# Tensor-engine operand layout and product order: token order of the transposed mix activations, and matmul order in the FFN input and second-block output projections

A Trainium2 kernel in raw Bass, reviewed for correctness before it was run.

## The reference

~~~python
import math
import jax
import jax.numpy as jnp
from jax import lax
import numpy as np
import jax, jax.numpy as jnp
D_MODEL = 2048
BATCH = 1
SEQ = 256
DEPTH = 1
MLA_HEADS = 8
QK_NOPE = 128
QK_ROPE = 64
V_HEAD = 128
Q_LORA = 512
KV_LORA = 512
ROPE_THETA = 10000.0
Q_BLOCK = 128
GDN_HEADS = 8
GDN_DK = 128
GDN_DV = 128
CONV_WIDTH = 4
CHUNK = 64
GDN_QK = GDN_HEADS * GDN_DK
GDN_V = GDN_HEADS * GDN_DV
CONV_CH = 2 * GDN_QK + GDN_V
D_FF = ((8 * D_MODEL // 3 + 255) // 256) * 256
EPS = 1e-6
IN_SIZES = (Q_LORA, KV_LORA, QK_ROPE, GDN_QK, GDN_QK, GDN_V, GDN_V, GDN_HEADS, GDN_HEADS, 2 * D_MODEL)
IN_WIDTH = Q_LORA + KV_LORA + QK_ROPE + 2 * GDN_QK + 2 * GDN_V + 2 * GDN_HEADS + 2 * D_MODEL
def _rmsnorm(x, w):
    xf = x.astype(jnp.float32)
    y = xf * lax.rsqrt(jnp.mean(xf * xf, axis=-1, keepdims=True) + EPS)
    return (y * w.astype(jnp.float32)).astype(x.dtype)
def _split_cols(p):
    outs, off = [], 0
    for n in IN_SIZES:
        outs.append(p[..., off:off + n])
        off += n
    return outs
def _rope_tables(positions):
    inv_freq = 1.0 / (ROPE_THETA ** (jnp.arange(0, QK_ROPE, 2, dtype=jnp.float32) / QK_ROPE))
    ang = positions.astype(jnp.float32)[..., None] * inv_freq
    return jnp.cos(ang), jnp.sin(ang)
def _rope(x, cos, sin):
    xf = x.astype(jnp.float32)
    x1, x2 = jnp.split(xf, 2, axis=-1)
    return jnp.concatenate([x1 * cos - x2 * sin, x2 * cos + x1 * sin], axis=-1).astype(x.dtype)
def _mla_branch(c_q, c_kv, k_pe, q_norm, kv_norm, w_uq, w_ukv, cos, sin):
    B, T, _ = c_q.shape
    q = (_rmsnorm(c_q, q_norm) @ w_uq).reshape(B, T, MLA_HEADS, QK_NOPE + QK_ROPE)
    q_nope, q_pe = q[..., :QK_NOPE], q[..., QK_NOPE:]
    q_pe = _rope(q_pe, cos[:, :, None, :], sin[:, :, None, :])
    kv = (_rmsnorm(c_kv, kv_norm) @ w_ukv).reshape(B, T, MLA_HEADS, QK_NOPE + V_HEAD)
    k_nope, v = kv[..., :QK_NOPE], kv[..., QK_NOPE:]
    k_pe = _rope(k_pe, cos, sin)
    scale = (QK_NOPE + QK_ROPE) ** -0.5
    outs = []
    for i in range(T // Q_BLOCK):
        q0, k_end = i * Q_BLOCK, (i + 1) * Q_BLOCK
        s = (jnp.einsum('bqhd,bkhd->bhqk', q_nope[:, q0:k_end], k_nope[:, :k_end])
             + jnp.einsum('bqhr,bkr->bhqk', q_pe[:, q0:k_end], k_pe[:, :k_end]))
        s = s.astype(jnp.float32) * scale
        mask = jnp.arange(k_end)[None, :] <= (q0 + jnp.arange(Q_BLOCK))[:, None]
        p = jax.nn.softmax(jnp.where(mask, s, -jnp.inf), axis=-1).astype(v.dtype)
        outs.append(jnp.einsum('bhqk,bkhd->bqhd', p, v[:, :k_end]))
    return jnp.concatenate(outs, axis=1).reshape(B, T, MLA_HEADS * V_HEAD)
def _causal_conv_silu(u, w):
    kern = w[:, None, :].astype(u.dtype)
    y = lax.conv_general_dilated(u, kern, window_strides=(1,), padding=[(CONV_WIDTH - 1, 0)],
                                 dimension_numbers=('NWC', 'WIO', 'NWC'),
                                 feature_group_count=u.shape[-1])
    return jax.nn.silu(y)
def _l2norm(x):
    xf = x.astype(jnp.float32)
    return xf * lax.rsqrt(jnp.sum(xf * xf, axis=-1, keepdims=True) + EPS)
def _gated_delta_chunked(q, k, v, beta, g):
    B, T, H, DK = q.shape
    DV = v.shape[-1]
    N = T // CHUNK
    to_chunks = lambda a: a.reshape(B, N, CHUNK, H, -1).transpose(0, 3, 1, 2, 4)
    q, k, v = to_chunks(q), to_chunks(k), to_chunks(v)
    beta = beta.reshape(B, N, CHUNK, H).transpose(0, 3, 1, 2)
    g = g.reshape(B, N, CHUNK, H).transpose(0, 3, 1, 2)
    G = jnp.cumsum(g, axis=-1)
    idx = jnp.arange(CHUNK)
    lower = idx[:, None] >= idx[None, :]
    strict = idx[:, None] > idx[None, :]
    diff = G[..., :, None] - G[..., None, :]
    decay = jnp.where(lower, jnp.exp(jnp.where(lower, diff, 0.0)), 0.0)
    kb = k * beta[..., None]
    Lmat = jnp.where(strict, jnp.einsum('bhncd,bhnsd->bhncs', kb, k) * decay, 0.0)
    A = Lmat + jnp.eye(CHUNK, dtype=jnp.float32)
    rhs = jnp.concatenate([v * beta[..., None], kb * jnp.exp(G)[..., None]], axis=-1)
    sol = lax.linalg.triangular_solve(A, rhs, left_side=True, lower=True, unit_diagonal=True)
    u, w = sol[..., :DV], sol[..., DV:]
    attn = jnp.where(lower, jnp.einsum('bhncd,bhnsd->bhncs', q, k) * decay, 0.0)
    def step(S, inp):
        q_c, k_c, u_c, w_c, G_c, a_c = inp
        v_new = u_c - jnp.einsum('bhcd,bhde->bhce', w_c, S)
        o = (jnp.einsum('bhcd,bhde->bhce', q_c * jnp.exp(G_c)[..., None], S)
             + jnp.einsum('bhcs,bhse->bhce', a_c, v_new))
        G_last = G_c[..., -1]
        k_dec = k_c * jnp.exp(G_last[..., None] - G_c)[..., None]
        S = S * jnp.exp(G_last)[..., None, None] + jnp.einsum('bhcd,bhce->bhde', k_dec, v_new)
        return S, o
    xs = tuple(jnp.moveaxis(a, 2, 0) for a in (q, k, u, w, G, attn))
    S0 = jnp.zeros((B, H, DK, DV), jnp.float32)
    _, o = lax.scan(step, S0, xs)
    return o.transpose(1, 0, 3, 2, 4).reshape(B, T, H, DV)
def _gdn_branch(qkv, z, b_logit, a_logit, conv_w, A_log, dt_bias, gdn_norm):
    B, T, _ = qkv.shape
    dtype = qkv.dtype
    qkv = _causal_conv_silu(qkv, conv_w)
    q = _l2norm(qkv[..., :GDN_QK].reshape(B, T, GDN_HEADS, GDN_DK)) * (GDN_DK ** -0.5)
    k = _l2norm(qkv[..., GDN_QK:2 * GDN_QK].reshape(B, T, GDN_HEADS, GDN_DK))
    v = qkv[..., 2 * GDN_QK:].reshape(B, T, GDN_HEADS, GDN_DV).astype(jnp.float32)
    beta = jax.nn.sigmoid(b_logit.astype(jnp.float32))
    g = -jnp.exp(A_log.astype(jnp.float32)) * jax.nn.softplus(a_logit.astype(jnp.float32) + dt_bias.astype(jnp.float32))
    o = _gated_delta_chunked(q, k, v, beta, g)
    o = o * lax.rsqrt(jnp.mean(o * o, axis=-1, keepdims=True) + EPS) * gdn_norm.astype(jnp.float32)
    o = o * jax.nn.silu(z.reshape(B, T, GDN_HEADS, GDN_DV).astype(jnp.float32))
    return o.reshape(B, T, GDN_V).astype(dtype)
def first_inputs(seed: int = 0) -> dict:
    key = jax.random.key(seed)
    ks = jax.random.split(key, 24)
    L, D = DEPTH, D_MODEL
    f32 = jnp.float32
    def nrm(k, shape, fan_in, gain=1.0):
        return gain * fan_in ** -0.5 * jax.random.normal(k, shape, f32)
    def gain(k, shape):
        return 1.0 + 0.02 * jax.random.normal(k, shape, f32)
    x = jax.random.normal(ks[0], (BATCH, SEQ, D), f32)
    c = jax.random.normal(ks[1], (BATCH, D), f32)
    positions = (jnp.arange(SEQ, dtype=jnp.int32)[None, :]
                 + jax.random.randint(ks[2], (BATCH, 1), 0, 1024, dtype=jnp.int32))
    dt = jnp.exp(jax.random.uniform(ks[15], (L, GDN_HEADS), f32, math.log(1e-3), math.log(1e-1)))
    return {
        'x': x,
        'c': c,
        'positions': positions,
        'w_ada': nrm(ks[3], (L, D, 6 * D), D, 0.5),
        'b_ada': 0.01 * jax.random.normal(ks[4], (L, 6 * D), f32),
        'norm_mix': gain(ks[5], (L, D)),
        'norm_ffn': gain(ks[6], (L, D)),
        'w_in': nrm(ks[7], (L, D, IN_WIDTH), D),
        'q_a_norm': gain(ks[8], (L, Q_LORA)),
        'kv_a_norm': gain(ks[9], (L, KV_LORA)),
        'w_uq': nrm(ks[10], (L, Q_LORA, MLA_HEADS * (QK_NOPE + QK_ROPE)), Q_LORA),
        'w_ukv': nrm(ks[11], (L, KV_LORA, MLA_HEADS * (QK_NOPE + V_HEAD)), KV_LORA),
        'w_o_mla': nrm(ks[12], (L, MLA_HEADS * V_HEAD, D), MLA_HEADS * V_HEAD),
        'conv_w': nrm(ks[13], (L, CONV_WIDTH, CONV_CH), CONV_WIDTH),
        'A_log': jnp.log(jax.random.uniform(ks[14], (L, GDN_HEADS), f32, 1.0, 16.0)),
        'dt_bias': dt + jnp.log(-jnp.expm1(-dt)),
        'gdn_norm': gain(ks[16], (L, GDN_DV)),
        'w_o_gdn': nrm(ks[17], (L, GDN_V, D), GDN_V),
        'w_o': nrm(ks[18], (L, D, D), D),
        'w_gate_up': nrm(ks[19], (L, D, 2 * D_FF), D),
        'w_down': nrm(ks[20], (L, D_FF, D), D_FF),
        'final_norm': gain(ks[21], (D,)),
    }
def first_block(x, c, positions, w_ada, b_ada, norm_mix, norm_ffn, w_in, q_a_norm, kv_a_norm,
              w_uq, w_ukv, w_o_mla, conv_w, A_log, dt_bias, gdn_norm, w_o_gdn, w_o,
              w_gate_up, w_down, final_norm):
    cos, sin = _rope_tables(positions)
    c_act = jax.nn.silu(c)
    for l in range(DEPTH):
        mod = c_act @ w_ada[l] + b_ada[l]
        sh_a, sc_a, gt_a, sh_f, sc_f, gt_f = [m[:, None, :] for m in jnp.split(mod, 6, axis=-1)]
        h = _rmsnorm(x, norm_mix[l]) * (1.0 + sc_a) + sh_a
        p = h @ w_in[l]
        c_q, c_kv, k_pe, q_g, k_g, v_g, z, b_logit, a_logit, gate_logits = _split_cols(p)
        y_a = _mla_branch(c_q, c_kv, k_pe, q_a_norm[l], kv_a_norm[l], w_uq[l], w_ukv[l], cos, sin) @ w_o_mla[l]
        qkv = jnp.concatenate([q_g, k_g, v_g], axis=-1)
        y_b = _gdn_branch(qkv, z, b_logit, a_logit, conv_w[l], A_log[l], dt_bias[l], gdn_norm[l]) @ w_o_gdn[l]
        g_a, g_b = jnp.split(jax.nn.sigmoid(gate_logits), 2, axis=-1)
        mix = (g_a * y_a + g_b * y_b) @ w_o[l]
        x = x + gt_a * mix
        h = _rmsnorm(x, norm_ffn[l]) * (1.0 + sc_f) + sh_f
        gate, up = jnp.split(h @ w_gate_up[l], 2, axis=-1)
        x = x + gt_f * ((jax.nn.silu(gate) * up) @ w_down[l])
    return _rmsnorm(x, final_norm)
N_MIXERS = 3
EXPAND = 2
D_INNER = EXPAND * D_MODEL
CHUNK_2 = 128
A_GROUPS = 8
A_GROUP_DIM = D_INNER // A_GROUPS
B_GROUPS = 8
B_GROUP_DIM = D_INNER // B_GROUPS
POOL_WINDOWS = (2, 4, 8, 16)
C_GROUPS = len(POOL_WINDOWS)
C_GROUP_DIM = D_INNER // C_GROUPS
def _layers_of_kind(kind):
    return len(range(kind, DEPTH, N_MIXERS))
def rmsnorm(x, g):
    xf = x.astype(jnp.float32)
    y = xf * lax.rsqrt(jnp.mean(xf * xf, axis=-1, keepdims=True) + EPS)
    return (y * g.astype(jnp.float32)).astype(x.dtype)
def gmlp_mixer(h, w_in, v_gain, w_s, b_s):
    bsz, seq, _ = h.shape
    z = h @ w_in
    u, v, gate = jnp.split(z, 3, axis=-1)
    u = jax.nn.gelu(u)
    v = rmsnorm(jax.nn.gelu(v), v_gain)
    vc = v.reshape(bsz, seq // CHUNK_2, CHUNK_2, A_GROUPS, A_GROUP_DIM)
    sv = jnp.einsum('gpq,bnqgc->bnpgc', w_s, vc) + b_s.T[None, None, :, :, None]
    y = u * sv.reshape(bsz, seq, D_INNER)
    return y, gate
def fourier_mixer(h, w_in, w_mix):
    bsz, seq, _ = h.shape
    z = h @ w_in
    xb, gate = jnp.split(z, 2, axis=-1)
    xg = xb.reshape(bsz, seq, B_GROUPS, B_GROUP_DIM).astype(jnp.float32)
    f = jnp.fft.fft2(xg, axes=(1, 3), norm="ortho").real.astype(xb.dtype)
    y = jnp.einsum('bsgc,gcd->bsgd', f, w_mix).reshape(bsz, seq, D_INNER)
    return y, gate
def pool_mixer(h, w_in, w_mix, scale):
    bsz, seq, _ = h.shape
    z = h @ w_in
    xc, gate = jnp.split(z, 2, axis=-1)
    xg = xc.reshape(bsz, seq, C_GROUPS, C_GROUP_DIM)
    t = jnp.arange(seq)
    pooled = []
    for gi, w in enumerate(POOL_WINDOWS):
        xi = xg[:, :, gi, :].astype(jnp.float32)
        csum = jnp.pad(lax.cumsum(xi, axis=1), ((0, 0), (1, 0), (0, 0)))
        lo = jnp.clip(t - w // 2, 0, seq - 1)
        hi = jnp.clip(t + w - 1 - w // 2, 0, seq - 1)
        wsum = jnp.take(csum, hi + 1, axis=1) - jnp.take(csum, lo, axis=1)
        cnt = (hi - lo + 1).astype(jnp.float32)[None, :, None]
        pooled.append(wsum / cnt - xi)
    p = jnp.stack(pooled, axis=2).astype(xc.dtype)
    y = jnp.einsum('bsgc,gcd->bsgd', p, w_mix).reshape(bsz, seq, D_INNER) * scale
    return y, gate
def second_inputs(seed: int = 0) -> dict:
    key = jax.random.key(seed)
    ks = jax.random.split(key, 20)
    na, nb, nc = _layers_of_kind(0), _layers_of_kind(1), _layers_of_kind(2)
    f32 = jnp.float32
    nrm = lambda k, shape, s: jax.random.normal(k, shape, f32) * s
    din = D_MODEL ** -0.5
    dout = D_INNER ** -0.5
    return {
        "x": jax.random.normal(ks[0], (BATCH, SEQ, D_MODEL), f32),
        "a_norm": 1.0 + nrm(ks[1], (na, D_MODEL), 0.05),
        "a_w_in": nrm(ks[2], (na, D_MODEL, 3 * D_INNER), din),
        "a_v_gain": 1.0 + nrm(ks[3], (na, D_INNER), 0.05),
        "a_w_s": nrm(ks[4], (na, A_GROUPS, CHUNK_2, CHUNK_2), 0.5 * CHUNK_2 ** -0.5),
        "a_b_s": 1.0 + nrm(ks[5], (na, A_GROUPS, CHUNK_2), 0.1),
        "a_w_out": nrm(ks[6], (na, D_INNER, D_MODEL), dout),
        "b_norm": 1.0 + nrm(ks[7], (nb, D_MODEL), 0.05),
        "b_w_in": nrm(ks[8], (nb, D_MODEL, 2 * D_INNER), din),
        "b_w_mix": nrm(ks[9], (nb, B_GROUPS, B_GROUP_DIM, B_GROUP_DIM), B_GROUP_DIM ** -0.5),
        "b_w_out": nrm(ks[10], (nb, D_INNER, D_MODEL), dout),
        "c_norm": 1.0 + nrm(ks[11], (nc, D_MODEL), 0.05),
        "c_w_in": nrm(ks[12], (nc, D_MODEL, 2 * D_INNER), din),
        "c_w_mix": nrm(ks[13], (nc, C_GROUPS, C_GROUP_DIM, C_GROUP_DIM), C_GROUP_DIM ** -0.5),
        "c_scale": 1.0 + nrm(ks[14], (nc, D_INNER), 0.1),
        "c_w_out": nrm(ks[15], (nc, D_INNER, D_MODEL), dout),
        "final_norm": 1.0 + nrm(ks[16], (D_MODEL,), 0.05),
    }
def second_block(x, a_norm, a_w_in, a_v_gain, a_w_s, a_b_s, a_w_out,
              b_norm, b_w_in, b_w_mix, b_w_out,
              c_norm, c_w_in, c_w_mix, c_scale, c_w_out, final_norm):
    for i in range(DEPTH):
        kind, j = i % N_MIXERS, i // N_MIXERS
        if kind == 0:
            h = rmsnorm(x, a_norm[j])
            y, gate = gmlp_mixer(h, a_w_in[j], a_v_gain[j], a_w_s[j], a_b_s[j])
            w_out = a_w_out[j]
        elif kind == 1:
            h = rmsnorm(x, b_norm[j])
            y, gate = fourier_mixer(h, b_w_in[j], b_w_mix[j])
            w_out = b_w_out[j]
        else:
            h = rmsnorm(x, c_norm[j])
            y, gate = pool_mixer(h, c_w_in[j], c_w_mix[j], c_scale[j])
            w_out = c_w_out[j]
        x = x + (y * jax.nn.silu(gate)) @ w_out
    return rmsnorm(x, final_norm)
def setup_inputs(seed=0):
    out = dict(first_inputs(seed))
    for name, value in second_inputs(seed + 1).items():
        if name != "x":
            out[name + "_2"] = value
    return out
def reference(
    x, c, positions, w_ada, b_ada, norm_mix, norm_ffn, w_in, q_a_norm, kv_a_norm, w_uq, w_ukv,
    w_o_mla, conv_w, A_log, dt_bias, gdn_norm, w_o_gdn, w_o, w_gate_up, w_down, final_norm,
    a_norm_2, a_w_in_2, a_v_gain_2, a_w_s_2, a_b_s_2, a_w_out_2, b_norm_2, b_w_in_2, b_w_mix_2,
    b_w_out_2, c_norm_2, c_w_in_2, c_w_mix_2, c_scale_2, c_w_out_2, final_norm_2,
):
    x = first_block(
        x, c, positions, w_ada, b_ada, norm_mix, norm_ffn, w_in, q_a_norm, kv_a_norm, w_uq,
        w_ukv, w_o_mla, conv_w, A_log, dt_bias, gdn_norm, w_o_gdn, w_o, w_gate_up, w_down,
        final_norm,
    )
    return second_block(
        x, a_norm_2, a_w_in_2, a_v_gain_2, a_w_s_2, a_b_s_2, a_w_out_2, b_norm_2, b_w_in_2,
        b_w_mix_2, b_w_out_2, c_norm_2, c_w_in_2, c_w_mix_2, c_scale_2, c_w_out_2, final_norm_2,
    )
_drawn_inputs = setup_inputs
def setup_inputs(seed=0):
    import zlib
    import numpy as np
    out = dict(_drawn_inputs(seed))
    spreads = {}
    factors = {'b_ada': 5.264,
     'norm_mix': 8.0,
     'norm_ffn': 8.0,
     'q_a_norm': 8.0,
     'kv_a_norm': 8.0,
     'gdn_norm': 8.0,
     'a_v_gain_2': 6.228}
    for name, (base, spread) in spreads.items():
        noise = np.random.default_rng([zlib.crc32(name.encode()), seed]).standard_normal(out[name].shape)
        drawn = base * np.exp(spread * noise) if base else spread * noise
        out[name] = jnp.asarray(drawn.astype(out[name].dtype))
    for name, factor in factors.items():
        out[name] = (out[name] * factor).astype(out[name].dtype)
    return out
~~~

## The kernel before

This version passed the check below.

Parts that the change does not touch are left out, as marked.

~~~python
import numpy as np
import concourse.bass as bass
from concourse import mybir
F32 = mybir.dt.float32
FR = mybir.dt.float32r
I32 = mybir.dt.int32
ACT = mybir.ActivationFunctionType
ALU = mybir.AluOpType
AX = mybir.AxisListType.X
P = 128
T = 256
D = 2048
FF = 5632
DI = 4096
NH = 8
EPS = 1e-6
SCALE = 192.0 ** -0.5
KB = 256
C_ID, C_ONE, C_TRI, C_PAIR, C_OFF, C_CM, C_INV, C_BM, C_ID16, C_NH, C_END = 0, 128, 256, 384, 512, 640, 768, 800, 808, 1064, 1072
O_CQ, O_CKV, O_KPE, O_Q, O_K, O_V, O_Z, O_BA, O_GATE = 0, 512, 1024, 1088, 2112, 3136, 4160, 5184, 5200
def shape_constants():
    i = np.arange(P)
# ... lines 23 to 36 left out
class Sems(dict):
# ... lines 38 to 40 left out
    def __missing__(self, name):
        self[name] = self.nc.alloc_semaphore(name)
# ... lines 43 to 52 left out
PARTS = [(0, 4), (4, 8), (8, 11)]
EXTRA_A, EXTRA_R = (4, 5, 6, 7), (8, 9)
class Job:
    def __init__(self, name, c, loads, nkt, n, x, side="tok", step=4, lazy=False, own=False):
        self.name, self.c, self.loads, self.nkt, self.n = name, c, loads, nkt, n
        self.x, self.side, self.step, self.lazy, self.own = x, side, step, lazy, own
        self.end = None
        self.blocks, self.extra, self.early, self.pace = None, (), 0, None
def make_jobs(a):
    def plain(w, c0, n=512):
        return lambda t0, nkt, dst: [(dst, w.rearrange("(t p) n -> p t n", p=P)[:, t0:t0 + nkt, c0:c0 + n])]
    def rowpart(w, r0, c0):
        return lambda t0, nkt, dst: [(dst, w.rearrange("(t p) n -> p t n", p=P)[:, r0 + t0:r0 + t0 + nkt, c0:c0 + 512])]
    def ba(t0, nkt, dst):
        w = a["w_in"].rearrange("(t p) n -> p t n", p=P)
        return [(dst[:, :, 0:64], w[:, t0:t0 + nkt, O_KPE:O_KPE + 64]),
                (dst[:, :, 64:80], w[:, t0:t0 + nkt, O_BA:O_BA + 16])]
    def heads(w, per, h0, nh, o, n):
        def loads(t0, nkt, dst):
            v = w.rearrange("(t p) (h n) -> p t h n", p=P, n=per)
            return [(dst[:, k, :].rearrange("p (h n) -> p h n", n=n), v[:, t0 + k, h0:h0 + nh, o:o + n]) for k in range(nkt)]
# ... lines 74 to 122 left out
class Layout:
    def __init__(self, nc):
# ... lines 125 to 141 left out
        self.dram_l = nc.dram_tensor("gdn_l", (P, 256), F32).ap()
        self.dram_x = nc.dram_tensor("gdn_x", (2, P, 256), F32).ap()
# ... lines 144 to 149 left out
        self.bank = [nc.alloc_psum_tensor(f"bank{i}", [P, 512], F32)[:, :] for i in range(8)]
        C = self.CST
# ... lines 152 to 253 left out
CHUNKS = [s + 512 * c for c in range(4) for s in (2048, 0)]
CHUNKS += [s + 512 * c for c in range(4) for s in (8192, 6144)]
CHUNKS += [4096 + 512 * c for c in range(4)] + [10240 + 512 * c for c in range(4)]
CHUNK_OF = {c0 // P: i for i, c0 in enumerate(CHUNKS)}
# ... lines 258 to 261 left out
class Schedule:
# ... lines 263 to 314 left out
    def stage_next(self):
# ... lines 316 to 334 left out
        k0, k1 = (0, hk) if h == 0 else (hk, nkt)
        hid = len(self.halves)
        place = self.free_place(j)
        self.place.append(place)
# ... lines 339 to 341 left out
        self.put("split", hid)
        if h == 0 and nkt > 1:
            self.staged[1] = 1
        else:
            self.marks[("raw_free", self.raw_slot(i))] = ("lo", hid + 1)
            self.staged = [i + 1, 0]
            self.issue_loads()
# ... lines 349 to 351 left out
    def fill(self, most):
        for _ in range(most):
            if self.staged[0] == len(self.units):
                return
            u = self.units[self.staged[0]]
# ... lines 357 to 359 left out
    def mod_reduce(self, ci):
# ... lines 361 to 366 left out
        q = 1 - self.current
        while self.pending[q] in self.bg or (not 2 <= self.left <= min(5, self.total - 2) and not self.forced):
            yield
            q = 1 - self.current
        self.put("mod", ci, q)
        self.put("mod_e", ci, q)
        self.ga_busy[ci % 2] = False
        self.have.add(("mod", ci))
        yield
    def front(self, jobs):
# ... lines 377 to 385 left out
        for ci in range(2):
            for q in range(4):
                if ci == 0 and q == 3:
                    self.put("columns")
                self.front_unit()
# ... lines 391 to 398 left out
        for c in range(4):
# ... lines 400 to 422 left out
            self.front_halves(jobs[3], where[jobs[3].name])
        self.have |= {("mod", ci) for ci in range(8)} | {("ht", kt) for kt in range(16)}
    def front_unit(self):
        i = self.staged[0]
# ... lines 427 to 457 left out
    def settle(self, key):
        n = 0
        while key not in self.have:
# ... lines 461 to 463 left out
            assert n < 1000, key
        self.forced = False
    def need(self, j, kt, tt=1):
        x = j.x
        if x in ("h2", "h3"):
            return (x, kt, tt)
        if x in ("ht", "omla", "lat0", "lat1"):
            return (x, kt)
        if x == "mix":
            return ("hl", "mix", kt // 4, kt // 2 % 2)
        if x == "ogdn":
            return (x, 1, kt // 4)
# ... lines 476 to 488 left out
    def retire(self, j, pr):
# ... lines 490 to 493 left out
        else:
            for _ in r:
                assert False, j.name
    def run(self, j):
        if j.own:
# ... lines 499 to 525 left out
    def run_blocks(self, j):
        self.current = pr = 1 - self.current
        self.finish(self.pending[pr])
        self.left = self.total = sum(j.blocks)
        first, steps = self.used, 2 * self.total
        for n, size in enumerate(j.blocks):
            for tt in range(2):
                for hid in range(first, first + size):
                    self.fill(2 if j.pace is None or (n, tt) != j.pace[0] else j.pace[1][hid - first])
                    while len(self.halves) <= hid:
                        self.stage_next()
                    hj, t0, nk = self.halves[hid][:3]
# ... lines 538 to 543 left out
                    self.left = (steps + 1) // 2
                    if hid + 1 == first + size and n + 1 == len(j.blocks):
                        j.end = self.used
                        if j.early:
# ... lines 548 to 550 left out
                    self.slot()
            first += size
    def done_tile(self, j, pr, tt):
        t, r, c = {"wo": (2, 0, j.c), "down": (3, 3, 3), "wout": (5, 7, 3)}[j.name]
# ... lines 555 to 564 left out
    def done(self, j, pr):
# ... lines 566 to 616 left out
        elif n == "og":
            self.put("og", c, pr)
            self.bg.append(self.to_hl("mix", c))
        elif n == "wo":
            self.settle(("gta", c))
# ... lines 622 to 764 left out
    def to_hl(self, kind, c):
        for _ in range(3 if kind == "mix" else 2):
            yield
        for g in range(2):
# ... lines 769 to 773 left out
    def gate_row(self, ci):
# ... lines 775 to 782 left out
        self.put("gt", name, ci % 4, ci, 4 + (self.hl_n + 2) % 4)
        self.ga_busy[ci % 2] = False
        for _ in range(2):
            yield
# ... lines 787 to 792 left out
    def turn_chunk(self, n, c):
        if n > 2:
            self.put("turn_f", n, c, (0, 1))
        if c == 2 and n < 5:
            yield
        self.put("turn_sq", n, c, (0, 1))
        yield
    def turn_last(self, n, bb):
# ... lines 801 to 823 left out
        for g in range(2, 4):
# ... lines 825 to 827 left out
            yield
        if bb and n == 2:
            self.bg.append(self.gate_bias("gtf"))
        elif bb:
            self.put("x3", m)
    def turn_group(self, n, bb, g):
        self.put("turn_g", n, bb, g)
        self.have |= {("h2" if n == 2 else "h3", 4 * g + k, bb) for k in range(4)}
    def v_stats(self):
        self.put("v_rs", self.ms())
# ... lines 838 to 850 left out
    def build(self):
        J = self.jobs
# ... lines 853 to 909 left out
CELL = count_cells()
RAW1_FREE = (("lo", 32), ("mod_t", 8))
def half_need(sch, j, kt, tt):
    x = j.x
    if x == "ht":
        return ("ht_lo", kt // 2 + 1)
    if x == "lat0":
# ... lines 917 to 920 left out
        return ("att_lo", kt + 1)
    if x == "ogdn":
        return ("og_lo", 3 + kt // 4)
    if x == "h2":
        return ("t2_lo", 4 * tt + kt // 4 + 1)
    if x == "h3":
        return ("t3_lo", 4 * (4 * tt + kt // 4 + 1))
    if x == "mix":
        return ("hl_lo", sch.hl_of["mix", kt // 4, kt // 2 % 2])
    if x[0] == "ff":
        return ("hl_lo", sch.hl_of["ff", PARTS[x[1]][0] + kt // 4, kt // 2 % 2])
    return ("hl_lo", sch.hl_of["y", 2 * x[1] + kt // 4, kt // 2 % 2])
def residual_number(j):
    return j.c if j.name == "wo" else 4 + 4 * j.c[0] + j.c[1] if j.name == "down" else 16 + 4 * j.c[0] + j.c[1]
def evicted(j):
    n, c = j.name, j.c
    if n in ("cq", "ckv"):
        return [("lat_n", 2 * c + 2)]
    if n == "sm":
        return [("smt", 1)]
    if n == "conv":
        return [("cv_d", 12 * c + 12)]
    if n in ("uqn", "ukk"):
        m = c + 1 + 2 * (n == "ukk")
        return [("qk_a", m), ("qk_d", m)]
    if n == "uqp":
        return [("rope", 24)]
    if n == "ukv":
        return [("vm_a", c + 1), ("vm_d", c + 1)]
    if n in ("wo", "down"):
        return [("to", 2 * residual_number(j) + 2)]
    if n == "wout":
        return [("xr", 2 * residual_number(j) + 2)]
    if n == "og":
        return [("mx", 4 * c + 3)]
    kind = {"ga": "ga", "om": "m", "z": "z", "gb": "gb", "gate": "sg", "up": "an", "v2": "gv_r", "u2": "ug", "g2": "sl2"}[n]
    return [(kind, 2 * c + 2)]
def operand(L, j):
    if j.x in ("ht", "mix", "h2", "h3"):
        return L.HTh, L.HTl, 0
    if j.x in ("lat0", "lat1"):
        return L.R2h, L.R2l, 4 * (j.x == "lat1")
    if j.x in ("omla", "ogdn") or j.x[0] == "y":
        return L.R2h, L.R2l, 0
    return L.aTh, L.aTl, 0
def pe_program(e, L, S, sch):
    W = Waits(e, S)
    bank, ident, ones = L.bank, L.ident, L.ones
    held = {n: [] for n in (0, 1, 4, 5, 6, 7)}
    def take(n):
        for name, value in held[n]:
            W.wait_ge(name, value)
    def four(dst, src):
        for i, s in enumerate(src):
            t = e.transpose(dst[:, i * P:(i + 1) * P], s, ident)
        return t
    for step in sch.steps:
        kind, args = step[0], step[1:]
        if kind == "columns":
            W.wait_ge("rows_in", 128)
            W.wait_ge("cst_in", 16)
            for n, (r, m) in enumerate(((0, 96), (1, 96), (2, 64))):
                e.transpose(bank[n][:, 0:m], L.rows[r][0:m, :], ident[0:m, 0:m]).then_inc(S["col_t"], 1)
                held[n // 2] = [("cols", 4)]
        elif kind == "mod":
            ci, q = args[:2]
            if q is None:
                n, i = (4 if ci == 1 else 5), args[2]
                b, rv = bank[n], L.raw(sch.raw_slot(i), 4, 512)
                W.wait_ge("ga_dve", ga_value(ci, 2))
                W.wait_ge("cst_in", 16)
                take(n)
                held[n] = [("mod", mod_value(ci))]
                for h in range(2):
                    e.matmul(b, ones, L.GA[:, ci % 2, h, :], start=h == 0, stop=False)
                W.wait_ge("cact", 3)
                W.wait_ge(f"raw{sch.raw_slot(i)}", sch.raw_value[i])
                for t in range(4):
                    i = e.matmul(b, L.CB[:, t, :], rv[:, t, :], start=False, stop=t == 3)
            else:
                W.wait_ge("ga_sum", ci - 7)
                take(q)
                held[q] = held[q] + [("mod", mod_value(ci))]
                for m in range(4):
                    i = e.matmul(bank[2 * q][:, m:m + 1], L.GA[:, ci % 2, 0, m * P:(m + 1) * P], ones[:, 0:1],
                                 start=True, stop=True)
            i.then_inc(S["mod_t"], 1)
        elif kind == "xt":
            W.wait_ge("xs", 2)
            W.wait_ge("cst_in", 16)
            for g in range(8):
                take(6 + g % 2)
                four(bank[6 + g % 2], [L.XS1[:, q % 2, (2 * g + q // 2) * P:(2 * g + q // 2 + 1) * P] for q in range(4)]
                     ).then_inc(S["xt_t"], 1)
                held[6 + g % 2] = [("xt_e", g + 1)]
        elif kind == "sm_t":
            W.wait_ge("smt", 1)
            for bb in range(2):
                i = e.transpose(bank[4][:, 80 * bb:80 * bb + 80], L.SMT[0:80, bb * P:bb * P + P], ident[0:80, 0:80])
            i.then_inc(S["sm_t"], 1)
            held[4] = [("rope", 12), ("b_tanh", 2), ("dt_y", 2)]
        elif kind == "half":
            hid, where = args[:2]
            tiles = args[2:] or (0, 1)
            j, t0, nk = sch.halves[hid][:3]
            hi, lo = L.halves(sch.place[hid], nk, j.n)
            xh, xl, x0 = operand(L, j)
            W.wait_ge("lo", hid + 1)
            for k in range(nk):
                W.wait_ge(*half_need(sch, j, t0 + k, tiles[-1]))
            if j.name == "sm":
                b, pr = (bank[4],), (4,)
            elif where == 3:
                b, pr = (bank[6], bank[7]), (6, 7)
            else:
                b, pr = (bank[2 * where], bank[2 * where + 1]), (where,)
            if t0 == 0 and tiles[0] == 0:
                for n in pr:
                    take(n)
            for k in range(nk):
                kt = t0 + k
                first, last = kt == 0, kt == j.nkt - 1
                ah, al = xh[:, x0 + kt, :], xl[:, x0 + kt, :]
                if j.side == "tok":
                    for tt in tiles:
                        o = b[tt][:, 0:j.n]
                        s = slice(tt * P, tt * P + P)
                        e.matmul(o, ah[:, s], hi[:, k, :], start=first, stop=False)
                        e.matmul(o, ah[:, s], lo[:, k, :], start=False, stop=False)
                        i = e.matmul(o, al[:, s], hi[:, k, :], start=False, stop=last)
                elif j.n == 80:
                    o = b[0][0:80, 0:T]
                    e.matmul(o, hi[:, k, :], ah, start=first, stop=False)
                    e.matmul(o, hi[:, k, :], al, start=False, stop=False)
                    i = e.matmul(o, lo[:, k, :], ah, start=False, stop=last)
                else:
                    for cb in range(j.n // P):
                        o = b[cb // 2][:, (cb % 2) * T:(cb % 2) * T + T]
                        s = slice(cb * P, cb * P + P)
                        e.matmul(o, hi[:, k, s], ah, start=first and cb % 2 == 0, stop=False, skip_group_check=True)
                        e.matmul(o, hi[:, k, s], al, start=False, stop=False, skip_group_check=True)
                        i = e.matmul(o, lo[:, k, s], ah, start=False, stop=last, skip_group_check=True)
            if tiles[-1] == 1:
                i.then_inc(S["half"], 1)
            elif t0 + nk == j.nkt and j.early:
                i.then_inc(S["tile"], 1)
            if t0 + nk == j.nkt:
                for n in pr:
                    held[n] = evicted(j)
        elif kind == "lat_t":
            c, g = args
            W.wait_ge("lat_n", 2 * c + 2)
            take(5 + g)
            four(bank[5 + g], [L.CQ[c][:, q % 2, (2 * g + q // 2) * P:(2 * g + q // 2 + 1) * P] for q in range(4)]
                 ).then_inc(S[f"lat{c}_t"], 1)
            held[5 + g] = [(f"lat{c}_lo", 2 * g + 2)]
        elif kind == "gates":
            W.wait_ge("g", 1)
            take(6)
            bk = bank[6]
            for bb in range(2):
                e.matmul(bk[:, 8 * bb:8 * bb + 8], L.tri, L.g[:, bb, :], start=True, stop=True)
                i = e.matmul(bk[:, 16 + 8 * bb:24 + 8 * bb], ones, L.g[:, bb, :], start=True, stop=True)
            i.then_inc(S["g_t"], 1)
            held[6] = [("Gc", 2)]
        elif kind == "kp":
            W.wait_ge("kp_dup", 2)
            take(6)
            bk = bank[6]
            for bb in range(2):
                i = e.transpose(bk[:, 64 + P * bb:64 + P * bb + P], L.KP[:, bb, :], ident)
            i.then_inc(S["kp_t"], 1)
            held[6] = [("kpt", 4)]
        elif kind == "qpt":
            W.wait_ge("rope", 24)
            for g in range(2):
                take(4 + g)
                four(bank[4 + g], [L.QP[:, q % 2, (2 * g + q // 2) * P:(2 * g + q // 2 + 1) * P] for q in range(4)]
                     ).then_inc(S["qp_t"], 1)
                held[4 + g] = [("qpt", g + 1)]
        elif kind == "att":
            i, = args
            if i >= 3:
# ... lines 1104 to 1109 left out
                e.matmul(bk[:, 0:P], L.VM[:, 0, h * P:(h + 1) * P], p[:, 0:P], start=True, stop=True)
                e.matmul(bk[:, P:T], L.VM[:, 0, h * P:(h + 1) * P], p[:, P:2 * P], start=True, stop=False)
                e.matmul(bk[:, P:T], L.VM[:, 1, h * P:(h + 1) * P], p[:, 2 * P:3 * P], start=False, stop=True
                         ).then_inc(S["att_o"], 1)
                held[7] = [("att_lo", h + 1)]
            if 2 <= i < NH + 2:
                h = i - 2
                W.wait_ge("prn", 2 * h + 2)
                take(6)
                four(bank[6], [L.PR[h % 2][:, q * P:(q + 1) * P] for q in range(3)]).then_inc(S["p_t"], 1)
                held[6] = [("pt", h + 1)]
            if i < NH:
                h = i
                bk = bank[4 + h % 2]
                W.wait_ge("qpt", 2)
                W.wait_ge("kpt", 4)
                W.wait_ge("qk_a", 4)
                W.wait_ge("qk_d", 4)
                take(4 + h % 2)
                for blk, c0, n in ((0, 0, P), (1, P, T)):
                    q = slice(blk * P, blk * P + P)
                    o = bk[:, c0:c0 + n]
                    e.matmul(o, L.qT[:, h, q], L.kT[:, h, 0:n], start=True, stop=False, skip_group_check=True)
                    t = e.matmul(o, L.QPT[:, h // 2, q], L.KPT[h % 2][:, 0:n], start=False, stop=True, skip_group_check=True)
                t.then_inc(S["sc"], 1)
                held[4 + h % 2] = [("pexp", 2 * h + 2)]
        elif kind == "nat":
            n, = args
            cv = L.CV[n % 2]
            W.wait_ge("cv_s", n + 1)
            for bb in range(2):
                take(4 + bb)
                four(bank[4 + bb], [cv[:, i * T + bb * P:i * T + bb * P + P] for i in range(4)]).then_inc(S["nat_t"], 1)
                held[4 + bb] = [("nat_c", 2 * n + bb + 1)]
        elif kind == "cell":
            pe_cell(e, L, S, W, held, args)
        elif kind == "og_t":
            tt, g = args
            i = 2 * tt + g
            o = L.NAT["q"][:, tt, 4 * g:4 * g + 4, :]
            W.wait_ge("og_z", i + 1)
            take(4 + i)
            four(bank[4 + i], [o[:, h, :] for h in range(4)]).then_inc(S["og_t"], 1)
            held[4 + i] = [("og_lo", i + 1)]
        elif kind == "hl":
            name, c, g, num = args
            src = L.MX[c % 2] if name == "mix" else L.AN if name == "ff" else L.YN
            if name == "mix":
                W.wait_ge("mx", 4 * c + 4)
            elif name == "ff":
                W.wait_ge("an", 2 * c + 2)
            else:
                W.wait_ge("yn", 2 * c + 2)
            n = 4 + (num - 1) % 4
            take(n)
            four(bank[n], [src[:, q % 2, (2 * g + q // 2) * P:(2 * g + q // 2 + 1) * P] for q in range(4)]
                 ).then_inc(S["hl_t"], 1)
            held[n] = [("hl_lo", num)]
        elif kind == "gt":
            name, c, ci, n = args
            W.wait_ge("ga_sum", ci - 7)
            take(n)
            e.matmul(bank[n], ones, L.GA[:, ci % 2, 0, :], start=True, stop=True).then_inc(S["mod_t"], 1)
            held[n] = [("gt", ci - 15)]
        elif kind == "turn_t":
            t, bb, g = args
            tile = 2 * (t - 2) + bb
            if t == 2:
                W.wait_ge("turn_d", 4 * bb + g + 1)
            elif g < 2:
                W.wait_ge("turn_d", 8 + 2 * bb + g + 1)
            else:
                W.wait_ge("turn_x", 2 * bb + g - 1)
            take(4 + g)
            src = L.XS if t == 2 else L.X
            four(bank[4 + g], [src[:, bb, (4 * g + q) * P:(4 * g + q + 1) * P] for q in range(4)]).then_inc(S["turn_t"], 1)
            held[4 + g] = [("t2_m" if t == 2 else "t3_lo", 16 * bb + 4 * g + 4)]
        elif kind == "wt":
            h, _ = args
            W.wait_ge("ws_in", 16)
            take(4 + h)
            four(bank[4 + h], [L.WS[:, 4 * h + i, :] for i in range(4)]).then_inc(S["ws_t"], 1)
            held[4 + h] = [("wt", 2 * h + 2)]
        elif kind == "sv":
            g, bb = args
            W.wait_ge("wt", 2 * (g // 4) + 2)
            W.wait_ge("gv_r", 2 * g + 2)
            take(6 + bb)
            e.matmul(bank[6 + bb], L.WT[:, bb, g, :], L.VN[:, bb, 512 * g:512 * g + 512], start=True, stop=True
                     ).then_inc(S["sv"], 1)
            held[6 + bb] = [("gm", 2 * g + bb + 1)]
def pe_cell(e, L, S, W, held, args):
    tt, g, name = args[:3]
    s = L.cell[g]
    na, nb = 4 + 2 * g, 5 + 2 * g
    a, b = (L.bank[n].rearrange("p (h d) -> p h d", d=P) for n in (na, nb))
    hs = slice(4 * g, 4 * g + 4)
    q, k, v = (L.NAT[x][:, tt, hs, :] for x in "qkv")
    kT, qT, AT, Lm, X, XT = s[2], s[3], s[4 * tt], s[1 + 4 * tt], s[6], s[7]
    mine, dve, act = S[f"c{g}_pe"], f"c{g}_dve", f"c{g}_act"
    def d(n):
        return CELL["dve", tt, n]
    def c(n):
        return CELL["act", tt, n]
    def turned(dst, src):
        for h in range(4):
            i = e.transpose(dst[:, h, :], src[:, h, :], L.ident)
        return i
    def each(dst, left, right):
        for h in range(4):
            i = e.matmul(dst[:, h, :], left[:, h, :], right[:, h, :], start=True, stop=True)
        return i
    if name == "decay":
# ... lines 1223 to 1274 left out
def act_program(e, L, S, sch):
    W = Waits(e, S)
    bank = L.bank
    for step in sch.steps:
# ... lines 1279 to 1292 left out
        elif kind == "split":
            hid, = args
            j, _, nk, i, k0, nkt = sch.halves[hid]
            rv = L.raw(sch.raw_slot(i), nkt, j.n)[:, k0:k0 + nk, :]
            hi, _ = L.halves(sch.place[hid], nk, j.n)
            W.wait_ge(f"raw{sch.raw_slot(i)}", sch.raw_value[i])
            W.wait_ge("half", sch.after[hid])
            if sch.place[hid] >= NHL:
                W.wait_ge(*extra_free(sch, sch.place[hid]))
            e.copy(hi, rv).then_inc(S["hi"], 1)
        elif kind == "x_rs":
            for b in range(2):
# ... lines 1305 to 1352 left out
        elif kind == "sm_c":
            W.wait_ge("sp_d", 2)
            e.activation(L.ab, L.ab, ACT.Exp, scale=-1.0).then_inc(S["sp_a"], 1)
            W.wait_ge("vec_in", 64)
            e.activation(L.eA, L.al, ACT.Exp).then_inc(S["sp_a"], 1)
        elif kind == "sm_d":
            W.wait_ge("sp_d", 3)
# ... lines 1360 to 1457 left out
        elif kind == "hl":
            name, c, g, num = args
            bk = bank[4 + (num - 1) % 4].rearrange("p (k t) -> p k t", t=T)
            W.wait_ge("hl_t", num)
            hi, _, k = hl_target(L, name, c, g)
            W.wait_ge("half", hl_free(sch, name, c))
            if name == "mix":
                e.activation(hi[:, k:k + 2, :], bk, ACT.Copy, scale=0.5).then_inc(S["hl_hi"], 1)
            else:
                e.copy(hi[:, k:k + 2, :], bk).then_inc(S["hl_hi"], 1)
        elif kind == "turn_sq":
            t, c, tiles = args
            r = c if t == 2 else 4 * (3 if t == 3 else 7) + c
            cs = slice(512 * c, 512 * c + 512)
            if t == 2:
                W.wait_ge("hl_t", 8)
            for bb in tiles:
                W.wait_ge("xr", 2 * r + bb + 1)
                W.wait_ge(f"t{t}_sq", turn_sq_before(t, c, bb))
                e.activation(L.JK[bb], L.X[:, bb, cs], ACT.Square, accum_out=L.turn_s1[t][:, bb, c:c + 1]
                             ).then_inc(S[f"t{t}_sq"], 1)
            for bb in tiles if t == 3 else ():
                W.wait_ge("t3_f", 2 * c + bb + 1)
                W.wait_ge("t3_sq", turn_sq_value(3, c, bb))
                e.activation(L.JK[bb], L.XS[:, bb, cs], ACT.Square, accum_out=L.turn_s2[:, bb, c:c + 1]
                             ).then_inc(S["t3_sq"], 1)
        elif kind == "turn_n" and args[0] == 3:
            t, bb, m = args
            W.wait_ge("rsq", m)
            W.wait_ge("turn_t", 8 * (t - 2))
            for c in (2, 3):
                cs = slice(512 * c, 512 * c + 512)
                W.wait_ge("t3_f", 2 * c + bb + 1)
                e.activation(L.X[:, bb, cs], L.XS[:, bb, cs], ACT.Copy, scale=L.turn_rr[:, bb:bb + 1]
                             ).then_inc(S["turn_x"], 1)
        elif kind == "turn_g":
            t, bb, g = args
            i, ts = 4 * bb + g, slice(bb * P, (bb + 1) * P)
            tm = L.TM[i % 2].rearrange("p (k t) -> p k t", t=P)
            W.wait_ge("turn_t", 8 * (t - 2) + i + 1)
# ... lines 1498 to 1546 left out
def act_cell(e, L, S, W, args):
    tt, g, name = args[:3]
    s = L.cell[g]
    a, b = (L.bank[n].rearrange("p (h d) -> p h d", d=P) for n in (4 + 2 * g, 5 + 2 * g))
    hs = slice(4 * g, 4 * g + 4)
    q, v = L.NAT["q"][:, tt, hs, :], L.NAT["v"][:, tt, hs, :]
    mine, pe, dve = S[f"c{g}_act"], f"c{g}_pe", f"c{g}_dve"
# ... lines 1554 to 1566 left out
    elif name == "NW":
        W.wait_ge(pe, m("NW"))
        e.copy(s[6], b).then_inc(mine, 1)
    elif name == "o" and tt == 0:
        W.wait_ge(pe, m("o"))
        e.copy(q, b).then_inc(mine, 1)
# ... lines 1573 to 1588 left out
def hl_target(L, name, c, g):
    if name == "mix":
        return L.HTh, L.HTl, 4 * c + 2 * g
    if name == "ff":
# ... lines 1593 to 1595 left out
def hl_free(sch, name, c):
    if name == "mix":
        return job_end(sch, "gb", 3)
    if name == "ff":
# ... lines 1600 to 1602 left out
def dve_program(e, L, S, sch):
    W = Waits(e, S)
    bank, COL = L.bank, L.COL
    turned = [0]
    def mean_eps(dst, ss, scale, num):
        e.tensor_scalar(dst, ss, scale, EPS, ALU.mult, ALU.add).then_inc(S["ms"], 1)
    def rope(dst, src, b, nh, call):
        c = L.COS[:, b, :].unsqueeze(1).to_broadcast([P, nh, 32])
        s = L.SIN[:, b, :].unsqueeze(1).to_broadcast([P, nh, 32])
        x1, x2 = src[:, :, 0:32], src[:, :, 32:64]
        m1 = L.RT[0][:, 0:nh * 32].rearrange("p (h n) -> p h n", n=32)
        m2 = L.RT[1][:, 0:nh * 32].rearrange("p (h n) -> p h n", n=32)
# ... lines 1615 to 1618 left out
        W.wait_ge("rope", 6 * call + 2)
        e.tensor_tensor(dst[:, :, 0:32], m1, m2, ALU.subtract).then_inc(S["rope"], 1)
        W.wait_ge("rope", 6 * call + 3)
        e.tensor_tensor(m1, x2, c, ALU.mult).then_inc(S["rope"], 1)
        e.tensor_tensor(m2, x1, s, ALU.mult).then_inc(S["rope"], 1)
        W.wait_ge("rope", 6 * call + 5)
        e.tensor_tensor(dst[:, :, 32:64], m1, m2, ALU.add).then_inc(S["rope"], 1)
    def turn_f(t, c, tiles):
        cs = slice(512 * c, 512 * c + 512)
        W.wait_ge("fn_in", 16 if t == 3 else 32)
        for bb in tiles:
            W.wait_ge("xr", 8 * (3 if t == 3 else 7) + 2 * c + bb + 1)
            if t == 3:
# ... lines 1632 to 1636 left out
    for step in sch.steps:
# ... lines 1638 to 1672 left out
        elif kind == "split":
            hid, = args
            j, _, nk, i, k0, nkt = sch.halves[hid]
            rv = L.raw(sch.raw_slot(i), nkt, j.n)[:, k0:k0 + nk, :]
            hi, lo = L.halves(sch.place[hid], nk, j.n)
            W.wait_ge(f"raw{sch.raw_slot(i)}", sch.raw_value[i])
            W.wait_ge("half", sch.after[hid])
            if sch.place[hid] >= NHL:
                W.wait_ge(*extra_free(sch, sch.place[hid]))
            W.wait_ge("hi", hid + 1)
            e.tensor_tensor(lo, rv, hi.bitcast(F32), ALU.subtract).then_inc(S["lo"], 1)
        elif kind == "x_rs":
            W.wait_ge("xsq", 2)
            mean_eps(L.rs1, L.ss1, 1.0 / D, args[0])
        elif kind in ("cam", "caf"):
            q, = args
            s = slice(4 * q, 4 * q + 4)
            j0 = (16 if kind == "cam" else 64) + 4 * q
            dst, col = (L.cAm, L.colNM) if kind == "cam" else (L.cAf, L.colNF)
            W.wait_ge("mod", mod_value(CHUNK_OF[j0]))
            e.scalar_tensor_tensor(out=dst[:, s], in0=L.MOD[:, j0:j0 + 4], scalar=1.0, in1=col[:, s],
                                   op0=ALU.add, op1=ALU.mult).then_inc(S[kind], 1)
        elif kind == "mod_e":
# ... lines 1696 to 1699 left out
            if q is None:
                b = bank[4 if ci == 1 else 5].rearrange("p (j n) -> p j n", n=P)
                W.wait_ge("mod", 3 * ci)
                e.tensor_tensor(L.JX, b, bm4(L.ident), ALU.mult).then_inc(S["mod"], 1)
                W.wait_ge("mod", 3 * ci + 1)
                e.tensor_reduce(L.craw[:, 0:4], L.JX, AX, ALU.add).then_inc(S["mod"], 1)
# ... lines 1706 to 1962 left out
        elif kind == "og":
# ... lines 1964 to 1966 left out
            W.wait_ge("m", 2 * c + 2)
            W.wait_ge("hl_t", sch.hl_of["mix", c - 2, 1] if c > 1 else 0)
            for g in range(2):
                W.wait_ge(f"c{g}_act", CELL["act", 1, "sq"])
# ... lines 1971 to 1977 left out
        elif kind == "hl":
# ... lines 1979 to 1987 left out
            else:
                e.tensor_tensor(lo, bk, hi.bitcast(F32), ALU.subtract).then_inc(S["hl_lo"], 1)
        elif kind == "gt":
            name, c, ci, n = args
            row = L.GT[:, 512 * c:512 * c + 512]
            W.wait_ge("bias_in", 16 if name == "gta" else 32)
            W.wait_ge("mod_t", ci + 1)
            e.tensor_tensor(row, bank[n], row, ALU.add).then_inc(S["gt"], 1)
        elif kind == "res":
            n, c, pr = args[:3]
# ... lines 1998 to 2073 left out
        elif kind == "up":
            c, pr = args
            W.wait_ge("half", job_end(sch, "up", c))
            W.wait_ge("sg", 2 * c + 2)
            W.wait_ge("hl_t", sch.hl_of["ff", c - 1, 1] if c else 0)
            for bb in range(2):
                e.tensor_tensor(L.AN[:, bb, :], bank[2 * pr + bb], L.SG[c % 2][:, bb, :], ALU.mult).then_inc(S["an"], 1)
# ... lines 2081 to 2115 left out
        elif kind == "yn":
            g, = args
            W.wait_ge("hl_t", sch.hl_of["y", g - 1, 1] if g else 0)
            for bb in range(2):
                W.wait_ge("sl2", 2 * g + bb + 1)
# ... lines 2121 to 2129 left out
def dve_cell(e, L, S, W, args, mean_eps):
# ... lines 2131 to 2142 left out
    def c(n):
        return CELL["act", tt, n]
    def spread_blocks(dst, rows):
        e.tensor_tensor(dst.rearrange("p h (b j) -> p h b j", j=16), rows.unsqueeze(2).to_broadcast([P, 4, 8, 16]),
                        L.bm.unsqueeze(1).unsqueeze(3).to_broadcast([P, 4, 8, 16]), ALU.mult).then_inc(mine, 1)
# ... lines 2148 to 2227 left out
def pool_program(e, L, S, sch):
    W = Waits(e, S)
    def power(dst, value, n, num):
        W.wait_ge("cst_in", 16)
        W.wait_ge("ms", num)
        e.tensor_tensor(dst, value, L.neg_half[:, 0:n], ALU.pow).then_inc(S["rsq"], 1)
    for step in sch.steps:
        kind, args = step[0], step[1:]
# ... lines 2236 to 2253 left out
def sp_program(e, L, S, sch, a, out):
    W = Waits(e, S)
# ... lines 2256 to 2258 left out
    for step in sch.steps:
# ... lines 2260 to 2262 left out
        elif kind == "load":
# ... lines 2264 to 2267 left out
            if u[0] == "w":
                _, j, t0, nkt = u
                for dst, src in j.loads(t0, nkt, L.raw(slot, nkt, j.n)):
                    e.dma_start(dst, src).then_inc(S[f"raw{slot}"], 16)
            else:
                _, ci, q = u
                src = a["w_ada"].rearrange("(p t) n -> p t n", p=P)[:, 4 * q:4 * q + 4, CHUNKS[ci]:CHUNKS[ci] + 512]
                e.dma_start(L.raw(slot, 4, 512), src).then_inc(S[f"raw{slot}"], 16)
        elif kind == "load_cst":
            e.dma_start(L.CST, a["cst"]).then_inc(S["cst_in"], 16)
# ... lines 2278 to 2287 left out
        elif kind == "load_vec":
            e.dma_start(L.al, spread_row(a["A_log"], 8)).then_inc(S["vec_in"], 16)
            e.dma_start(L.dtb, spread_row(a["dt_bias"], 8)).then_inc(S["vec_in"], 16)
            e.dma_start(L.gn, spread_row(a["gdn_norm"], P)).then_inc(S["vec_in"], 16)
# ... lines 2292 to 2305 left out
        elif kind == "gdn_back":
            W.wait_ge("inv", 32)
            for n, src in enumerate((L.XB, L.XTB)):
                e.dma_start(L.dram_x[n].rearrange("p (i j) -> p i j", j=16), src).then_inc(S["gx_out"], 16)
        elif kind == "gdn_back2":
            W.wait_ge("gx_out", 32)
            for n, dst in enumerate((L.CX, L.CXT)):
                src = L.dram_x[n].rearrange("(t h b) (i j) -> (b i) t h j", t=2, h=8, j=16)
                e.dma_start(dst, src).then_inc(S["gx_in"], 16)
        elif kind == "load_x2":
            W.wait_ge("og_t", 4)
# ... lines 2317 to 2337 left out
        elif kind == "u":
# ... lines 2339 to 2341 left out
            src = a["a_v_gain_2"].rearrange("(a n) -> a n", a=1)[:, 512 * g:512 * g + 512].to_broadcast([P, 512])
            e.dma_start(L.GV[g % 2], src).then_inc(S[f"gain_in{g % 2}"], 16)
        elif kind == "end":
            bb, _ = args
# ... lines 2346 to 2350 left out
def program(nc, a, out):
    S, L = Sems(nc), Layout(nc)
# ... lines 2353 to 2358 left out
_LAYER = ("w_ada", "b_ada", "norm_mix", "norm_ffn", "w_in", "q_a_norm", "kv_a_norm", "w_uq", "w_ukv", "w_o_mla",
          "conv_w", "A_log", "dt_bias", "gdn_norm", "w_o_gdn", "w_o", "w_gate_up", "w_down",
          "a_norm_2", "a_w_in_2", "a_v_gain_2", "a_w_s_2", "a_b_s_2", "a_w_out_2")
_WHOLE = ("c", "positions", "final_norm", "final_norm_2")
def kernel(**inputs):
# ... lines 2364 to 2372 left out
    for name, v in host.items():
# ... lines 2374 to 2376 left out
        views[name] = nc.dram_tensor(key, v.shape, mybir.dt.from_np(v.dtype), kind="ExternalInput").ap()
    out = nc.dram_tensor("out_dram", (T, D), F32, kind="ExternalOutput").ap()
# ... lines 2379 to 2382 left out
~~~

## The change

The change gives three families of token-major matmuls their own instruction pattern. For `mix`, the transposes in `hl` write the two token tiles interleaved column by column, and the `wo` matmuls read them back through the same helper, `token_tile`. The `y` jobs alternate between the two token tiles product by product when both are computed together. The `h2` jobs take the low activation product before the low weight product. Each output is still the same sum of three hi/lo products.

~~~diff
--- before.py
+++ after.py
@@ -962,8 +962,12 @@
         return L.R2h, L.R2l, 4 * (j.x == "lat1")
     if j.x in ("omla", "ogdn") or j.x[0] == "y":
         return L.R2h, L.R2l, 0
     return L.aTh, L.aTl, 0
+def token_tile(x, row, tt):
+    if x == "mix":
+        return row.rearrange("p (c t) -> p t c", t=2)[:, tt, :]
+    return row[:, tt * P:tt * P + P]
 def pe_program(e, L, S, sch):
     W = Waits(e, S)
     bank, ident, ones = L.bank, L.ident, L.ones
     held = {n: [] for n in (0, 1, 4, 5, 6, 7)}
@@ -1040,15 +1044,26 @@
             for k in range(nk):
                 kt = t0 + k
                 first, last = kt == 0, kt == j.nkt - 1
                 ah, al = xh[:, x0 + kt, :], xl[:, x0 + kt, :]
-                if j.side == "tok":
+                if j.x[0] == "y" and len(tiles) == 2:
+                    for n in range(3):
+                        for tt in tiles:
+                            a, w = (ah, ah, al)[n][:, tt * P:tt * P + P], (hi, lo, hi)[n][:, k, :]
+                            i = e.matmul(b[tt], a, w, start=first and n == 0, stop=last and n == 2)
+                elif j.x == "h2":
+                    for tt in tiles:
+                        s = slice(tt * P, tt * P + P)
+                        e.matmul(b[tt], ah[:, s], hi[:, k, :], start=first, stop=False)
+                        e.matmul(b[tt], al[:, s], hi[:, k, :], start=False, stop=False)
+                        i = e.matmul(b[tt], ah[:, s], lo[:, k, :], start=False, stop=last)
+                elif j.side == "tok":
                     for tt in tiles:
                         o = b[tt][:, 0:j.n]
-                        s = slice(tt * P, tt * P + P)
-                        e.matmul(o, ah[:, s], hi[:, k, :], start=first, stop=False)
-                        e.matmul(o, ah[:, s], lo[:, k, :], start=False, stop=False)
-                        i = e.matmul(o, al[:, s], hi[:, k, :], start=False, stop=last)
+                        ht, lt = token_tile(j.x, ah, tt), token_tile(j.x, al, tt)
+                        e.matmul(o, ht, hi[:, k, :], start=first, stop=False)
+                        e.matmul(o, ht, lo[:, k, :], start=False, stop=False)
+                        i = e.matmul(o, lt, hi[:, k, :], start=False, stop=last)
                 elif j.n == 80:
                     o = b[0][0:80, 0:T]
                     e.matmul(o, hi[:, k, :], ah, start=first, stop=False)
                     e.matmul(o, hi[:, k, :], al, start=False, stop=False)
@@ -1161,10 +1176,12 @@
             else:
                 W.wait_ge("yn", 2 * c + 2)
             n = 4 + (num - 1) % 4
             take(n)
-            four(bank[n], [src[:, q % 2, (2 * g + q // 2) * P:(2 * g + q // 2 + 1) * P] for q in range(4)]
-                 ).then_inc(S["hl_t"], 1)
+            for q in range(4):
+                dst = token_tile(name, bank[n][:, q // 2 * T:q // 2 * T + T], q % 2)
+                t = e.transpose(dst, src[:, q % 2, (2 * g + q // 2) * P:(2 * g + q // 2 + 1) * P], ident)
+            t.then_inc(S["hl_t"], 1)
             held[n] = [("hl_lo", num)]
         elif kind == "gt":
             name, c, ci, n = args
             W.wait_ge("ga_sum", ci - 7)
~~~

## The check

The check is the build for the chip, then a run in the instruction-level simulator with its race detector on. The run must end, and the outputs must be finite and agree with the reference within bounds. The ways it can end:

A. it passes
B. a data race: two accesses to the same memory (SBUF, PSUM or DRAM) that nothing orders, a PSUM bank conflict among them
C. a semaphore race: a wait that different increments can meet, or an increment or clear that is not ordered with a wait and can change what the wait sees
D. deadlock or hang: instructions wait on each other for ever, whether the build finds the cycle, the simulator stops, or the run times out
E. NaN or inf turns up in an output or on the way
F. wrong values: finite, but they differ from the reference by more than the check allows
G. a read of memory that was never written or still holds another tile's data, or an access out of bounds
H. the build refuses the kernel: no space, an operand or instruction that the hardware rules do not allow, or a check of the builder such as low-precision accumulation
I. the chip stops the program with an error

## The review, before the run

**Least trusted: the columns of `HTh`/`HTl` that `mix` and `h2` share.** `operand` returns `L.HTh, L.HTl, 0` for `ht`, `mix`, `h2` and `h3`, so `h2` replaces `mix` in place.
- Before the change, token tile 0 was columns 0..127 and tile 1 was columns 128..255.
- Now `row.rearrange("p (c t) -> p t c", t=2)[:, tt, :]` puts tile 0 on the even columns and tile 1 on the odd columns of all 256.
- The successor keeps the old split. `turn_g` uses `ts = slice(bb * P, (bb + 1) * P)`, and the `h2` branch reads `tt * P` slices.

This matters because `wo` can finish one tile at a time.
- `done_tile` lists `"wo": (2, 0, j.c)`, and `run_blocks` runs a whole block for tile 0 and then for tile 1.
- The PE raises `S["tile"]` when tile 0 ends early.
- Tile 0's residual, norm, `turn_t` and `turn_g` can therefore run between tile 1's halves.
- `turn_g` for `bb = 0` fills columns 0..127 of rows 4g..4g+3. Tile 1 of `wo` still needs the 64 odd columns in that range.

The visible order is `W.wait_ge("turn_t", 8 * (t - 2) + i + 1)`. It covers PE work issued before that transpose, not later `wo` halves. Under the old layout that was enough, since tile 0's columns had no reader left.

Whether the overlap happens depends on hidden block sizes and yields.
- `wo` has 16 K-tiles, or 8 halves if each holds two.
- If the last block holds all 8, tile 1 reads rows 12..15 in slots 7 and 8. A `turn_t` with g = 3 placed before slot 8 can leave an unordered read and write, unless another wait orders them.
- If the last block is 4 or 5 halves, the norm chain probably trails tile 1 and PE order covers it.
- A hidden wait in `turn_g` on the end of `wo` would also close it. The old layout did not require one.

**Mix layout itself: consistent.** For q, the transpose writes base `q // 2 * T` with parity `q % 2`. The visible ACT `hl` copies `(k t)` rows whole, and the low-part pass appears elementwise as well. `wo` reads with the same helper. For `ff` and `y`, the destination equals the old `i * P` slice.

**Strided PSUM output: safe.** The transposes are fp32. The Trainium skill's PSUM page limits the pairing trouble to 1- and 2-byte transposes. The four outputs are disjoint and cover all 512 columns. Any clearing of written bits leaves the data, as with the earlier four transposes per bank.

**Strided stationary operand: probably legal.** Step 2 in float32r stays element-aligned, and no visible rule forbids it.

**`y` branch.** Each tile has its own bank. `first and n == 0` starts each bank once and `last and n == 2` stops it once. The final instruction is tile 1's last product, so `S["half"]` still follows all six products. One-tile passes fall through to the old order. The loop's `n` is reassigned before `held[n]` uses it, and `a` shadows nothing in `pe_program`.

**`h2` branch.** The gate and up jobs are token-major and 512 wide, so `b[tt]` is the whole bank. The order is hi·hi, lo·hi, hi·lo, with one start and one stop. The waits on `lo` and `t2_lo` precede all three products.

**Semaphores.** `hl_t` still rises once per four transposes, on the last. `half` and `tile` increments are unchanged, so no wait changes its count.

**Numerics.** Only the order of a few fp32 additions changes.

The reorderings close cleanly. The lost disjointness between `wo` tile 1 and `h2` tile 0 is not closed by any visible line. If they overlap, the race detector should report it before the outputs are compared.

A 36%, B 51%, C 1%, D 1%, E 1%, F 5%, G 1%, H 4%, I 0%.

Forecast: B.

## The result

The version failed with a data race.

~~~text
RaceCondition: Single-core race (core 0)
WRITE(HTh_49) without proper synchronization with prior op READ(HTh_49) which is PE instruction #3931, but this WRITE is only synchronized with PE instructions through #3925.
Prior Instruction I-5549 :  PE Matmult out=[dt.float32@bank3_set:[[512, 128], [1, 512]]] in=[dt.float32r@WL_54_set+3072:[[4096, 128], [1, 512]], dt.float32r@HTh_49_set+2561:[[4096, 128], [2, 128]]] start_tensor_calc=False stop_tensor_calc=False tile_size=(128, 128) tile_position=(0, 0) 
Current Instruction I-13781 : ACT TensorCopy wait:S[t2_m]>=12 out=[dt.float32r@HTh_49_set+2048:[[4096, 128], [256, 4], [1, 128]]] in=[dt.float32@A_61_set+17408:[[25600, 128], [1, 512]]]  update:S[t2_hi]++1
~~~

## The repair

A later version passed the same check. Against the failing version:

~~~diff
--- before.py
+++ after.py
@@ -958,19 +958,19 @@
 def operand(L, j):
     if j.x in ("ht", "mix", "h2", "h3"):
         return L.HTh, L.HTl, 0
     if j.x in ("lat0", "lat1"):
         return L.R2h, L.R2l, 4 * (j.x == "lat1")
     if j.x in ("omla", "ogdn") or j.x[0] == "y":
         return L.R2h, L.R2l, 0
     return L.aTh, L.aTl, 0
 def token_tile(x, row, tt):
-    if x == "mix":
+    if x == "ff":
         return row.rearrange("p (c t) -> p t c", t=2)[:, tt, :]
     return row[:, tt * P:tt * P + P]
 def pe_program(e, L, S, sch):
     W = Waits(e, S)
     bank, ident, ones = L.bank, L.ident, L.ones
     held = {n: [] for n in (0, 1, 4, 5, 6, 7)}
     def take(n):
         for name, value in held[n]:
             W.wait_ge(name, value)
@@ -1053,19 +1053,19 @@
                 elif j.x == "h2":
                     for tt in tiles:
                         s = slice(tt * P, tt * P + P)
                         e.matmul(b[tt], ah[:, s], hi[:, k, :], start=first, stop=False)
                         e.matmul(b[tt], al[:, s], hi[:, k, :], start=False, stop=False)
                         i = e.matmul(b[tt], ah[:, s], lo[:, k, :], start=False, stop=last)
                 elif j.side == "tok":
                     for tt in tiles:
                         o = b[tt][:, 0:j.n]
-                        ht, lt = token_tile(j.x, ah, tt), token_tile(j.x, al, tt)
+                        ht, lt = token_tile(j.x[0], ah, tt), token_tile(j.x[0], al, tt)
                         e.matmul(o, ht, hi[:, k, :], start=first, stop=False)
                         e.matmul(o, ht, lo[:, k, :], start=False, stop=False)
                         i = e.matmul(o, lt, hi[:, k, :], start=False, stop=last)
                 elif j.n == 80:
                     o = b[0][0:80, 0:T]
                     e.matmul(o, hi[:, k, :], ah, start=first, stop=False)
                     e.matmul(o, hi[:, k, :], al, start=False, stop=False)
                     i = e.matmul(o, lo[:, k, :], ah, start=False, stop=last)
                 else:
~~~

## Which parts matter

Each of these was run through the same check:

- only the part of the repair at lines 967 to 967 (from `if x == "mix":`) of the failing version: gave wrong values ("output 0 (1, 256, 2048): relative error 1.310e+00 (under 2e-2 is asked for); farthest at (0, 159, 610): 3.5099496841430664 for -7.690550804138184")
- only the part of the repair at lines 1062 to 1062 (from `ht, lt = token_tile(j.x, ah, tt), token_tile(j.x, al, tt)`) of the failing version: gave wrong values ("output 0 (1, 256, 2048): relative error 1.397e+00 (under 2e-2 is asked for); farthest at (0, 159, 610): 3.0064334869384766 for -7.690550804138184")

## Why

The fault is the interleaved layout for `mix`, made by two lines of the failing version that work together. `if x == "mix":` in `token_tile` puts token tile 0 on the even columns and tile 1 on the odd columns of each 256-column row. `ht, lt = token_tile(j.x, ah, tt), token_tile(j.x, al, tt)` makes the matmuls read it back that way. `mix` and `h2` share `L.HTh, L.HTl`, and `h2` is still written with `ts = slice(bb * P, (bb + 1) * P)`.

The message can be decoded with 256 elements per K-row.

- The read is `HTh_49_set+2561` with `[2, 128]`. Since 2561 = 10·256 + 1, this is row kt = 10, odd columns 1 to 255, tile 1. Step 2 on `HTh` comes only from the `mix` case of `token_tile`. The `WL` operand makes it the `ht`·`lo` product.
- The write is `HTh_49_set+2048` with `[256, 4], [1, 128]`. Since 2048 = 8·256, it covers rows 8 to 11, columns 0 to 127. With `wait:S[t2_m]>=12`, which equals 16·0 + 4·2 + 4, this is `turn_g` for t = 2, bb = 0, g = 2.

The two overlap in row 10 on the 64 odd columns 1 to 127, which hold tokens 128 to 191 of `mix`.

Tile 0 of `wo` finishes first, which lets its `h2` turn begin. The PE issues tile 0's `turn_t` transposes, and tile 1's remaining `wo` matmuls follow them. ACT waits for the transposes and for `t2_m`, which order it only after earlier PE work. The message says so: synchronized through #3925, while the read is #3931. Nothing makes ACT wait for the later matmuls.

Before the change, tile 1 read columns 128 to 255 and the write took 0 to 127, so the same missing order was harmless.

The repair adds no wait. It gives the bytes back their disjointness.

- `if x == "ff":` makes the `hl` transposes write `mix` plainly and interleave `ff` instead. By `operand`, `ff` lies in `L.aTh, L.aTl`, while `h2` and `h3` lie in `L.HTh, L.HTl`.
- `j.x[0]` in the reader turns the tuple of an `ff` job into `"ff"` and the string `"mix"` into `"m"`. So `ff` is read interleaved and `mix` plainly.

This cures the fault, because `wo` tile 1 no longer reads any column that tile 0's `turn_g` writes.

The runs of parts show that either line alone ends the reported race and breaks the agreement of writer and reader.

- With line 967 alone, `ff` is written interleaved. The reader compares a tuple with `"ff"`, finds it false and reads plainly. The result was relative error 1.310.
- With line 1062 alone, `mix` is still written interleaved but read plainly. The result was 1.397.

In both cases column 2c + t holds token 128t + c, so the matmul takes the wrong tokens. For example, column 159 holds token 207.

The `y` branch and the reordered `h2` products stay in the passing version and have nothing to do with the fault. The transpose loop in `hl` stays too; it writes whichever layout `token_tile` gives. Dropping the interleave altogether, or making `turn_g` wait for the end of `wo`, should also remove the race; neither was run, and such a wait must not hold back a step that `wo` itself needs.

The evidence does not settle the block sizes of `wo`, which PE instructions stand between #3925 and #3931, or whether `HTl` and other rows raced too. Only the first race is reported.

## On a chip

Yes, it could do harm: if the ACT copy ran ahead of the PE, tile 1 of `wo` would multiply `h2` values in place of `mix` values and give wrong sums for tokens among 128 to 191. This rests on the code and on the Trainium skill's architecture page, by which engines run in parallel and only a semaphore orders them. Nothing shown tells whether the chip's timing would let the copy arrive first.

## The review in hindsight

The review was right in letter and cause. The deciding step was to set the new columns of the `mix` reader beside the next writer of the same buffer: `operand` gives `mix` and `h2` the same `HTh`, and `turn_g` still writes columns 0..127 for `bb = 0`. It then noticed that `wo` can finish tile 0 before tile 1, and that the wait on `turn_t` covers "PE work issued before that transpose, not later `wo` halves". The message says the same with #3925 and #3931.

Its worked example used g = 3 and rows 12..15. The reported pair is g = 2 and row 10, which fits the same argument. It left the overlap open because block sizes and yields are hidden, and said so; the lines shown do not decide that.

Its closures also held. The strided transpose output, the strided stationary operand, and the `y` and `h2` orders all survive in the version that passed, with the interleave moved to `ff`.

## What to carry to other kernels

When a change permutes columns inside a buffer, look up every other tenant of that buffer and check whether reader and next writer were safe through a semaphore or only because they touched different bytes. A wait on one PE matmul or transpose covers the PE work before it, not matmuls issued later, so an early start on one tile without a further wait depends on the tiles staying apart. A layout helper used by both writer and reader must choose the same layout on both sides: here each half of the repair alone removed the reported race and gave wrong values.
